# Two-sequence encoder block with latent attention, Fourier mixing and feed-forward layers

A Trainium2 kernel in Tile, and a series of changes to it. Each change is traced through the code, then its result is given.

The kernel runs two sequences of 1024 rows through normalisation with modulation, latent attention beside a Fourier branch, and a feed-forward network. Most large products use operands that `split` divides into a ScalarE copy `hi` and a VectorE residual `lo`, and `mm3` sums three TensorE matmuls of them in PSUM. Intermediates such as `wq_d`, `wo_d` and `lat_d` go through tiles of a DRAM pool between the stages. Tiles with one tag share its `bufs` slots, and a slot passes on once every access to its holder is done, so early weight tiles such as `wq` sit in slots that later activations use. Tile derives the waits from tile accesses, while `issue_after` and `behind()` add issue-order edges on the engine of the instruction they name.

## The inputs

The reference program's inputs, by name, type and shape:

~~~text
x_prompt: float32 [1, 1024, 1024]
x_sample: float32 [1, 1024, 1024]
c_prompt: float32 [1, 1024]
c_sample: float32 [1, 1024]
w_ada: float32 [1, 1024, 6144]
b_ada: float32 [1, 6144]
g_mix: float32 [1, 1024]
w_in: float32 [1, 1024, 960]
g_q_lat: float32 [1, 256]
w_uq: float32 [1, 256, 768]
g_kv_lat: float32 [1, 128]
w_ukv: float32 [1, 128, 1024]
w_four: float32 [1, 8, 64, 64]
w_out: float32 [1, 1024, 1024]
g_ffn: float32 [1, 1024]
w_gate: float32 [1, 1024, 2816]
w_up: float32 [1, 1024, 2816]
w_down: float32 [1, 2816, 1024]
g_final: float32 [1024]
~~~

## The kernel

This version passes the check below. Parts that the changes do not touch are left out, as marked.

~~~python
import functools
import math
from contextlib import ExitStack
import numpy as np
import concourse.bass as bass
import concourse.tile as tile
from concourse import mybir
from concourse.masks import make_identity
from concourse._compat import with_exitstack
F32 = mybir.dt.float32
F32R = mybir.dt.float32r
BF16 = mybir.dt.bfloat16
AF = mybir.ActivationFunctionType
ALU = mybir.AluOpType
AX = mybir.AxisListType
PSUM = bass.MemoryType.PSUM
DRAM = bass.MemoryType.DRAM
P = 128
D = 1024
N = 1024
NC = D // P
HEADS = 4
NOPE = 128
ROPE = 64
VD = 128
QL = 256
KVL = 128
DZ = QL + KVL + ROPE
G = 8
GD = 64
NOUT = 6
VALS = 18
FF = 2816
NF = FF // P
EPS = 1e-6
SCALE = 1.0 / math.sqrt(NOPE + ROPE)
NCOS = 256
NNYQ = 24
NZC = NCOS + NNYQ
NZS = 256
NCS = NZC + NZS
NY2 = 2 * NNYQ
ZOW = 4
NTE = 258
NT = 514
@with_exitstack
def hybrid_encoder_kernel(ctx: ExitStack, tc: tile.TileContext, a: dict):
    nc = tc.nc
    here = {}
    def rd(t):
        return t.bitcast(F32)
    def split(hi, lo, src):
        here["a"] = nc.scalar.copy(hi, src).ins
        here["v"] = nc.vector.tensor_tensor(out=lo, in0=src, in1=rd(hi), op=ALU.subtract).ins
    def first(early, late):
        tc.add_manual_dep(late, early.name, mybir.DependencyInfo(mybir.DependencyClass.NoSync, mybir.DependencyReason.DATA),
                          reason="order")
    def behind():
        st = ExitStack()
        st.enter_context(tc.issue_after(here["a"]))
        st.enter_context(tc.issue_after(here["v"]))
        return st
    def mm3(out, lh, ll, rh, rl, first, last, cont=False):
        nc.tensor.matmul(out, lh, rh, start=first, stop=False, skip_group_check=cont)
        nc.tensor.matmul(out, lh, rl, start=False, stop=False, skip_group_check=cont)
        nc.tensor.matmul(out, ll, rh, start=False, stop=last, skip_group_check=cont)
    const = ctx.enter_context(tc.tile_pool(name="const", bufs=1))
    tiny = ctx.enter_context(tc.tile_pool(name="tiny", bufs=4))
    dram = ctx.enter_context(tc.tile_pool(name="dram", bufs=1, space=DRAM))
    ident = const.tile([P, P], F32, name="ident")
    make_identity(nc, ident)
    identr = const.tile([P, P], F32R, name="identr")
    nc.vector.tensor_copy(identr, ident)
    mhalf = const.tile([P, 2], F32, name="mhalf")
    nc.gpsimd.memset(mhalf, -0.5)
    cmask = const.tile([P, 8], F32, name="cmask")
    const.tile([P, 8], F32, name="phase")
    nc.sync.dma_start(cmask, a["cmask"])
    def rstd(ms, n, rest=None):
        v = tiny.tile([P, 2], F32, name="rs_v")[:, :n]
        y = tiny.tile([P, 2], F32, name="rs_y")[:, :n]
        w = tiny.tile([P, 2], F32, name="rs_w")[:, :n]
        r = tiny.tile([P, 2], F32, name="rs_r")[:, :n]
# ... lines 84 to 93 left out
    s1 = [const.tile([P, NC], F32, name=f"s1_{s}") for s in range(2)]
    sh1 = [const.tile([P, NC], F32, name=f"sh1_{s}") for s in range(2)]
    s2 = [const.tile([P, NC], F32, name=f"s2_{s}") for s in range(2)]
    sh2 = [const.tile([P, NC], F32, name=f"sh2_{s}") for s in range(2)]
    ga_d = dram.tile([P, 512], F32, name="ga_d")
    sc_d = dram.tile([P, NC, 32], F32, name="sc_d")
    wq_d = dram.tile([P, 2, 768], F32, name="wq_d")
    wo_d = dram.tile([P, 4, D], F32, name="wo_d")
    wm_d = [dram.tile([P, 4, D], F32, name=f"wm_d{s}") for s in range(2)]
    wn_d = dram.tile([NY2, D], F32, name="wn_d")
    hc_d = [dram.tile([P, 4, 4, 512], F32, name=f"hc_d{s}") for s in range(2)]
    lat_d = [[dram.tile([P, 4, N], F32, name=f"lat_d{s}{i}") for i in range(2)] for s in range(2)]
    ckv_d = [[dram.tile([P, 8, KVL], F32, name=f"ckv_d{s}{i}") for i in range(2)] for s in range(2)]
    fo_d = [dram.tile([N, D], F32, name=f"fo_d{s}") for s in range(2)]
    x2_d = [dram.tile([N, D], F32, name=f"x2_d{s}") for s in range(2)]
    s_d = [dram.tile([7, NF // 2, P, 512], F32, name=f"s_d{s}") for s in range(2)]
    t_d = dram.tile([4, NF // 2, P, 512], F32, name="t_d")
    h2_d = [dram.tile([P, NC, N], F32, name=f"h2_d{s}") for s in range(2)]
    xs = [a["x0"], a["x1"]]
    ys = [a["y0"], a["y1"]]
    def sub(out, x, y, eng):
        return eng.tensor_tensor(out=out, in0=x, in1=y, op=ALU.subtract).ins
    def add(out, x, y, eng):
        return eng.tensor_tensor(out=out, in0=x, in1=y, op=ALU.add).ins
    def rows(j, u):
        return slice(512 * u + P * j, 512 * u + P * j + P)
    def mod_vecs(mr, bank, bT, gT, bcol, gi, sv, shv):
# ... lines 121 to 123 left out
        for s in range(2):
            for j in range(2):
# ... lines 126 to 128 left out
                nc.vector.tensor_tensor(
                    out=sv[s][:, 4 * j : 4 * j + 4], in0=pt[:, :, 64 + 32 * j + s],
                    in1=bT[:, bcol + 8 + 4 * j : bcol + 12 + 4 * j], op=ALU.add)
            nc.vector.scalar_tensor_tensor(out=sv[s], in0=sv[s], scalar=1.0, in1=gT[:, gi, :], op0=ALU.add, op1=ALU.mult)
    zpool = ExitStack()
    zp = zpool.enter_context(tc.tile_pool(name="zp", bufs=1, side="right", reuse_waits="tile"))
    zc = [zp.tile([P, 4, NZC], F32, name=f"zc{s}") for s in range(2)]
    zs = [zp.tile([P, 4, NZS], F32, name=f"zs{s}") for s in range(2)]
    zo = [zp.tile([ZOW, NZC], F32, name="zo"), zp.tile([1, NZC], F32, name="zo1")]
    with ExitStack() as st:
        p1b = st.enter_context(ExitStack())
        w2 = p1b.enter_context(tc.tile_pool(name="p1b", bufs=1, side="right", reuse_waits="tile"))
        w = st.enter_context(tc.tile_pool(name="p1", bufs=1, reuse_waits="tile"))
        pp = st.enter_context(tc.tile_pool(name="p1_ps", bufs=8, space=PSUM, reuse_waits="tile"))
        def bank():
            return pp.tile([P, 512], F32, tag="b", name="bank")
        def xtile():
            return w2.tile([P, D], F32, tag="x", name="xt", bufs=4)
        def stile(name):
            return w.tile([P, 512], F32, tag="sk", name=name, bufs=3)
        wuqT = w.tile([P, HEADS, QL], F32, tag="hh0", name="wuqT")
        wq = w.tile([P, 2, 768], F32, tag="hl1", name="wq")
        w.tile([P, 40], F32, name="phase_wz")
        wz_h = w.tile([P, NC, DZ], F32R, name="wz_h")
        wz_l = w.tile([P, NC, DZ], F32R, name="wz_l")
        wcs_h = w.tile([P, NC, NCS], F32R, name="wcs_h")
        wcs_l = w.tile([P, NC, NCS], F32R, name="wcs_l")
        ropec = w.tile([P, 8, ROPE], F32, name="ropec")
        ropes = w.tile([P, 8, ROPE], F32, name="ropes")
        c2 = w.tile([P, P], F32, name="c2")
        lw = w.tile([P, 4, P], F32, name="lw")
        zoc = [w.tile([P, NC, ZOW], F32R, name=f"zoc{i}") for i in range(2)]
        cT = w.tile([P, NC, 2], F32, name="cT")
        scT = w.tile([P, NC, 32], F32, name="scT")
        bT = w.tile([P, 48], F32, name="bT")
        gT = w.tile([P, 2, NC], F32, name="gT")
# ... lines 165 to 169 left out
        def wada_tile():
            return w2.tile([P, 4, 512], F32, tag="wada", name="wada", bufs=2)
# ... lines 172 to 178 left out
        def mod_mm(key, c, wt):
            if c == 0:
                mods[key] = bank()
            for j in range(4):
                nc.tensor.matmul(
                    mods[key][32 * j : 32 * j + 32, :], scT[:, c, :], wt[:, j, :], start=(c == 0), stop=(c == NC - 1))
        def mod_row(key):
            mr = stile("modrow")
            nc.vector.tensor_copy(mr, mods.pop(key))
            return mr
        def fold_loads():
            wukT = w.tile([P, HEADS, KVL], F32, tag="lh", name="wukT", bufs=2)
            nc.sync.dma_start(wukT, a["wukT"])
            nc.sync.dma_start(wuqT, a["wuqT"])
            gkvr = w.tile([P, KVL], F32, tag="t1", name="gkvr", bufs=2)
            nc.sync.dma_start(gkvr, a["gkvr"].partition_broadcast(P))
            gq = w.tile([P, 3], F32, name="gq")
            nc.sync.dma_start(gq, a["gq"])
            return wukT, gkvr, gq
        def fold_q(wukT, gkvr, gq):
            for h in range(HEADS):
                ps = bank().rearrange("p (a b) -> p a b", a=4)
                for c in range(2):
                    nc.tensor.matmul(ps[:, c, :], wuqT[:, h, c * P : (c + 1) * P], wukT[:, h, :], start=True, stop=True)
                    nc.vector.scalar_tensor_tensor(
                        out=wq[:, c, h * P : (h + 1) * P], in0=ps[:, c, :], scalar=gq[:, c : c + 1], in1=gkvr,
                        op0=ALU.mult, op1=ALU.mult)
        def wo_load(i, t):
            nc.sync.dma_start(t, a["w_out"][2 * i * P : 2 * (i + 1) * P, :].rearrange("(b p) n -> p b n", p=P))
            return t
        def fold_out(h, wo2, wuvT, gq):
            for g in range(2):
                gs = slice(512 * g, 512 * g + 512)
                ps = bank()
                nc.tensor.matmul(ps, wuvT[:, h, :], wo2[:, h % 2, gs], start=True, stop=True)
                so = stile("so")
                nc.vector.tensor_scalar(out=so, in0=ps, scalar1=gq[:, 2:3], scalar2=None, op0=ALU.mult)
                nc.sync.dma_start(wo_d[:, h, gs], so)
        def fold_pe(wpe, gq):
            for c in range(2):
                nc.vector.tensor_scalar(
                    out=wq[:, c, 512:768], in0=wpe[:, c, :], scalar1=gq[:, c : c + 1], scalar2=None, op0=ALU.mult)
            nc.sync.dma_start(wq_d, wq)
        def small_weights():
            w4 = w.tile([P, 4, 2, GD], F32, tag="gah0", name="w4")
            nc.sync.dma_start(w4, a["w4"])
            for b in range(2):
                pr = slice(64 * b, 64 * b + 64)
                for k, op in enumerate((ALU.add, ALU.subtract)):
                    nc.vector.tensor_tensor(out=lw[pr, :, 64 * k + 32 * b : 64 * k + 32 * b + 32], in0=w4[pr, :, 0, 0:32],
                                            in1=w4[pr, :, 1, 0:32], op=op)
                nc.vector.tensor_copy(lw[pr, :, 64 + 32 * b], w4[pr, :, 0, 32])
        def extras():
            cols1 = [(2 * D, D), (5 * D, D)]
            wo2 = wo_load(1, wada_tile().rearrange("p a b -> p (a b)").rearrange("p (a b) -> p a b", a=2))
            yield
            fold_out(2, wo2, wuvT, gq)
            wt = mod_load(0, cols1, wada_tile())
            yield
            fold_out(3, wo2, wuvT, gq)
            yield
            wo4 = []
# ... lines 241 to 250 left out
            with behind():
                small_weights()
# ... lines 253 to 257 left out
            for g in range(2):
                gs = slice(512 * g, 512 * g + 512)
                ga = [w.tile([P, 512], F32, tag=f"gah{s}", name="gah") for s in range(2)]
# ... lines 261 to 263 left out
                for c in range(4):
# ... lines 265 to 269 left out
                    for s in range(2):
                        so = stile("so")
                        nc.vector.tensor_tensor(out=so, in0=ps, in1=ga[s], op=ALU.mult)
                        nc.sync.dma_start(wm_d[s][:, c, gs], so)
                        if k == 1:
                            nc.sync.dma_start(
                                wn_d[NNYQ * s : NNYQ * s + NNYQ, gs].rearrange("(k r) n -> r k n", k=3)[4 * i : 4 * i + 4],
                                so[0:97:32, :].unsqueeze(1).broadcast_to([4, 3, 512]))
                    if c % 2 == 1:
                        yield
            yield
        def wz_load(i, t):
            t = t[:, : 4 * DZ].rearrange("p (a b) -> p a b", a=4)
            nc.sync.dma_start(t, a["wz"][:, i : i + 4, :])
            return t
        def wz_split(i, t):
            for b in range(0, 4, 2):
                split(wz_h[:, i + b : i + b + 2, :], wz_l[:, i + b : i + b + 2, :], t[:, b : b + 2, :])
# ... lines 288 to 303 left out
        def x_load(k):
            s, j = pairs[k]
            st1["x", k] = [xtile() for _ in range(2)]
            for u in range(2):
                nc.sync.dma_start(st1["x", k][u], xs[s][rows(j, u), :])
        def norm(k):
            if ("x", k) not in st1:
                x_load(k)
            ms = tiny.tile([P, 2], F32, name="ms")
            xt = st1["x", k]
            for u in range(2):
                t = xt[u]
                jk = w.tile([P, D], BF16, tag="junk", name="junk", bufs=1)
                nc.scalar.activation(jk, t, AF.Square, scale=1.0 / 32.0, accum_out=ms[:, u : u + 1])
            r = rstd(ms, 2)
            for u in range(2):
                nc.vector.tensor_scalar(out=xt[u], in0=xt[u], scalar1=r[:, u : u + 1], scalar2=None, op0=ALU.mult)
        def flip(k, g):
            s, j = pairs[k]
            if g == 0:
                st1["hf", k] = w2.tile([P, NC, 2, P], F32, tag="hf", name="hf", bufs=1)
                st1["hh", k] = w.tile([P, NC, 2, P], F32R, tag=f"hh{k % 2}", name="hh")
                st1["hl", k] = w.tile([P, NC, 2, P], F32R, tag=f"hl{k % 2}", name="hl")
            hf, xt = st1["hf", k], st1["x", k]
            pt = bank().rearrange("p (c u t) -> p c u t", c=2, u=2)
            for c in range(2):
                for u in range(2):
                    cc = 2 * g + c
                    nc.tensor.transpose(pt[:, c, u, :], xt[u][:, cc * P : (cc + 1) * P], ident)
            for c in range(2):
                cc = 2 * g + c
                sc, sh = s1[s][:, cc : cc + 1], sh1[s][:, cc : cc + 1]
                if k == 0 and c == 1:
                    nc.vector.tensor_scalar(out=hf[:, cc], in0=pt[:, c], scalar1=sc, scalar2=sh, op0=ALU.mult, op1=ALU.add)
                else:
                    nc.scalar.activation(hf[:, cc], pt[:, c], AF.Identity, bias=sh, scale=sc)
            gs = slice(2 * g, 2 * g + 2)
            split(st1["hh", k][:, gs], st1["hl", k][:, gs], hf[:, gs])
        def evenodd(k, i):
            hf = st1["hf", k] if i == 0 else st1.pop(("hf", k))
            f = w.tile([P, NC, P], F32, tag="eo", name="eo", bufs=1)
            fh = w.tile([P, NC, P], F32R, tag=f"eoh{i}", name="eoh", bufs=1)
            fl = w.tile([P, NC, P], F32R, tag=f"eol{i}", name="eol", bufs=1)
            for g in range(2):
                gs = slice(4 * g, 4 * g + 4)
                nc.gpsimd.tensor_tensor(out=f[:, gs], in0=hf[:, gs, 0, :], in1=hf[:, gs, 1, :], op=(ALU.add, ALU.subtract)[i])
                split(fh[:, gs], fl[:, gs], f[:, gs])
            st1["eo", k, i] = (fh, fl)
        def zproj(k, u):
            s, j = pairs[k]
            hh, hl_ = st1["hh", k], st1["hl", k]
            ti = 4 * u + j
            pz = bank()
            for c in range(NC):
                mm3(pz[:, :DZ], hh[:, c, u, :], hl_[:, c, u, :], wz_h[:, c, :], wz_l[:, c, :], c == 0, c == NC - 1)
            jk = w.tile([P, D], BF16, tag="junk", name="junk", bufs=1)
            mz = tiny.tile([P, 2], F32, name="mz")
            nc.scalar.activation(jk[:, :QL], pz[:, :QL], AF.Square, scale=1.0 / 16.0, accum_out=mz[:, 0:1])
            here["sq"] = nc.scalar.activation(jk[:, QL : QL + KVL], pz[:, QL : QL + KVL], AF.Square,
                                              scale=1.0 / math.sqrt(KVL), accum_out=mz[:, 1:2]).ins
            rz = rstd(mz, 2)
            sk = stile("lat")
            kp = pz[:, QL + KVL : DZ]
            t1 = w.tile([P, 2 * ROPE], F32, tag="t1", name="t1", bufs=2)
            nc.vector.tensor_tensor(out=t1[:, :64], in0=kp, in1=ropec[:, ti, :], op=ALU.mult)
            nc.vector.tensor_tensor(out=t1[:, 64:96], in0=kp[:, 32:], in1=ropes[:, ti, :32], op=ALU.mult)
            nc.vector.tensor_tensor(out=t1[:, 96:], in0=kp[:, :32], in1=ropes[:, ti, 32:], op=ALU.mult)
            for d in range(2):
                nc.gpsimd.tensor_tensor(out=sk[:, 384 + 64 * d : 448 + 64 * d], in0=t1[:, :64], in1=t1[:, 64:], op=ALU.add)
            nc.vector.tensor_scalar(out=sk[:, :QL], in0=pz[:, :QL], scalar1=rz[:, 0:1], scalar2=None, op0=ALU.mult)
            nc.vector.tensor_scalar(out=sk[:, QL : QL + KVL], in0=pz[:, QL : QL + KVL], scalar1=rz[:, 1:2],
                                    scalar2=None, op0=ALU.mult)
            kv = w.tile([P, 2, KVL], F32R, tag="kv", name="kv", bufs=2)
            split(kv[:, 0, :], kv[:, 1, :], sk[:, QL : QL + KVL])
            for i in range(2):
                nc.sync.dma_start(ckv_d[s][i][:, ti, :], rd(kv[:, i, :]))
            st1["sk", k, u] = sk
        def latents(k, u):
            s, j = pairs[k]
            ti = 4 * u + j
            sk = st1.pop(("sk", k, u))
            pl = bank()
            for c in range(4):
                nc.tensor.transpose(pl[:, c * P : (c + 1) * P], sk[:, c * P : (c + 1) * P], ident)
            lh = w.tile([P, 512], F32R, tag="lh", name="lh", bufs=2)
            ll = w.tile([P, 512], F32R, tag="ll", name="ll", bufs=2)
            split(lh, ll, pl)
            for i, t in enumerate((lh, ll)):
                nc.sync.dma_start(lat_d[s][i][:, :, ti * P : ti * P + P], rd(t).rearrange("p (a b) -> p a b", a=4))
        def fourier_in(k, i):
# ... lines 394 to 423 left out
        def wide(tag, shape=(P, 4, 512)):
            return (w2 if tag == "hf" else w).tile(list(shape), F32, tag=tag, name="wide")
        cols0 = [(0, 2048)]
        def chunk(c, tag=None):
            return mod_load(c, cols0, wada_tile() if tag is None else wide(tag))
        def wf_load(q):
            t = w.tile([P, 4, 256], F32, tag=("eoh0", "eol0", "eoh1", "eol1")[q], name="wf", bufs=1)
            nc.sync.dma_start(t, a["wfT"][:, :, 256 * q : 256 * q + 256])
            return t
        fq = fold_loads()
        gq = fq[2]
        nc.sync.dma_start(c2, a["c2"])
        ch = {0: chunk(0), 1: chunk(1), 2: chunk(2, "hh1"), 3: chunk(3, "hl0")}
        wf = [wf_load(q) for q in range(2)]
        x_load(0)
        nc.sync.dma_start(bT, a["bT"])
        nc.sync.dma_start(gT, a["gT"])
        fold_q(*fq)
        nc.gpsimd.memset(lw, 0.0)
# ... lines 443 to 448 left out
        mod_mm(0, 3, ch[3])
        ch[6] = chunk(6, "hl0")
        wz0 = wz_load(0, wide("hf", (P, 4 * 512)))
        norm(0)
# ... lines 453 to 463 left out
        wpe = w.tile([P, 2, HEADS * ROPE], F32, tag="lh", name="wpe", bufs=2)
        nc.sync.dma_start(wpe, a["wpe"])
        wuvT = w.tile([P, HEADS, KVL], F32, tag="gah1", name="wuvT")
        nc.sync.dma_start(wuvT, a["wuvT"])
        wo2 = wo_load(0, wada_tile().rearrange("p a b -> p (a b)").rearrange("p (a b) -> p a b", a=2))
        mod_mm(0, 6, ch[6])
        wz_split(0, wz0)
        mod_mm(0, 7, ch[7])
        mod_vecs(mod_row(0), bank, bT, gT, 0, 0, s1, sh1)
        for g in range(2):
            flip(0, g)
        with behind():
            wz_split(4, wz1)
        for g in range(2, 4):
            flip(0, g)
        evenodd(0, 0)
        with behind():
            fold_pe(wpe, gq)
# ... lines 482 to 486 left out
        def pair(k, also=None):
# ... lines 488 to 493 left out
            if also is not None:
                with tc.issue_after(here["sq"]):
                    also(1)
            if 0 < k < nk - 1:
# ... lines 498 to 501 left out
            if k == 0:
                fold_out(0, wo2, wuvT, gq)
                flip(k + 1, 0)
                flip(k + 1, 1)
                fold_out(1, wo2, wuvT, gq)
            if k < nk - 1:
                latents(k, 0)
# ... lines 509 to 532 left out
        wr = P2.enter_context(tc.tile_pool(name="praw", bufs=1, side="right", reuse_waits="tile"))
        tb = [[None] * 2, [None] * 2]
        zh = {}
        def zsplit(s):
            z = [[wr.tile([P, 4, NCOS], F32R, tag=f"z{k}{i}", name=f"zh{k}{i}", bufs=1) for i in range(2)]
                 for k in range(2)]
            od = [wr.tile([P, NCOS], F32R, tag=f"zo{i}", name=f"zod{i}", bufs=1) for i in range(2)]
# ... lines 540 to 549 left out
        def raw_tile(name):
            return wr.tile([P, NT], F32, tag="raw", name=name, bufs=5)
# ... lines 552 to 559 left out
        tb[0] = [wr.tile([P, 2, NT], F32R, name=f"tb0{i}") for i in range(2)]
        tm = wr.tile([P, NTE], F32R, name="tm")
        pair(nk - 1, zpart)
        with tc.issue_after(here["sq"]):
            for c in range(2):
                split(tb[0][0][:, c, :], tb[0][1][:, c, :], raws[0, c])
            nc.scalar.copy(tm, raws[2, 0][:, :NTE])
    S = {}
    def add_x(i):
# ... lines 569 to 571 left out
        pc = tiny.tile([P, 1], F32, name="pc")
        place = nc.gpsimd.tensor_tensor(out=pc, in0=S["rr"], in1=S["rr"], op=ALU.add).ins
        with tc.issue_after(place):
            nc.gpsimd.dma_start(fo_d[s][bs, gs], xs[s][bs, gs], accum_op=ALU.add)
    def half(name):
        return e.tile([P, 512], F32, tag="hv", name=name, bufs=2)
    def load_seq(s, lat):
        ckv = [e.tile([P, 8, KVL], F32R, tag=f"ckv{i}", name=f"ckv{i}", bufs=1) for i in range(2)]
# ... lines 580 to 584 left out
    def load_q(s, b):
        ql = [e.tile([P, 2, 256], F32R, tag=f"ql{i}", name=f"ql{i}", bufs=2) for i in range(2)]
        for i in range(2):
            nc.sync.dma_start(rd(ql[i]), lat_d[s][i][:, 0:2, 256 * b : 256 * b + 256])
        S["q", s, b] = ql
    def sk_tile():
        return e.tile([P, HEADS, P], F32R, tag="sk", name="qsk", bufs=2)
    def qp_tile():
        return e.tile([P, HEADS, P], F32R, tag="qp", name="qp", bufs=4)
    def qa_tiles():
        return [e.tile([P, 256], F32R, tag=f"qa{i}", name=f"qa{i}", bufs=3) for i in range(2)]
    def rope_q(s, b, u, bankf):
# ... lines 597 to 600 left out
        for c in range(2):
            mm3(pq[:, :256], ql[0][:, c, us], ql[1][:, c, us], wq_h[:, c, 512:], wq_l[:, c, 512:], c == 0, c == 1)
        pv = pq[:, :256].rearrange("p (h r) -> p h r", h=HEADS)
        t1 = half("qt1").rearrange("p (k h r) -> p k h r", k=2, h=HEADS)
        cb = rc[:, ti : ti + 1, :].broadcast_to([P, HEADS, ROPE])
        sb = rs[:, ti : ti + 1, :].broadcast_to([P, HEADS, ROPE])
        nc.vector.tensor_tensor(out=t1[:, 0], in0=pv, in1=cb, op=ALU.mult)
        nc.vector.tensor_tensor(out=t1[:, 1, :, :32], in0=pv[:, :, 32:], in1=sb[:, :, :32], op=ALU.mult)
# ... lines 609 to 614 left out
    def rope_flip(s, b, u, pt):
        sk = S.pop(("sk", s, b, u))
        for h in range(HEADS):
            nc.tensor.transpose(pt[:, h, :], sk[:, h, :], identr)
        qp = qp_tile()
        nc.scalar.copy(qp, rd(pt))
        S["qp", s, b, u] = qp
# ... lines 622 to 630 left out
    def stage3_loads():
        wq_h = e.tile([P, 2, 768], F32R, name="wq_h")
        wq_l = e.tile([P, 2, 768], F32R, name="wq_l")
        half("hv")
        rc = e.tile([P, 8, ROPE], F32, name="rc")
        rs = e.tile([P, 8, ROPE], F32, name="rs")
        lat = [e.tile([P, 2, N], F32R, tag=f"lat0{i}", name=f"lat0{i}") for i in range(2)]
        sk_tile()
        load_q(0, 0)
        for c in range(2):
            wqr = e.tile([P, 768], F32, tag=f"ckv{c}", name="wqr", bufs=1)
            nc.sync.dma_start(wqr, wq_d[:, c])
            split(wq_h[:, c, 512:768], wq_l[:, c, 512:768], wqr[:, 512:768])
            split(wq_h[:, c, 0:512], wq_l[:, c, 0:512], wqr[:, 0:512])
# ... lines 645 to 649 left out
    with ExitStack() as st:
        early = st.enter_context(ExitStack())
        wa = early.enter_context(tc.tile_pool(name="p2a", bufs=1, reuse_waits="tile"))
        w = st.enter_context(tc.tile_pool(name="p2", bufs=1, side="right", reuse_waits="tile"))
        pp = st.enter_context(tc.tile_pool(name="p2_ps", bufs=8, space=PSUM, reuse_waits="tile"))
        def bank2():
            return pp.tile([P, 512], F32, tag="b", name="bank")
        wms = {}
        zn = [wa.tile([P, 4, NY2], F32R, name=f"zn{i}") for i in range(2)]
        zno = [wa.tile([P, NY2], F32R, name=f"zno{i}") for i in range(2)]
        An = [w.tile([P, 2, 2], F32R, name=f"An{i}") for i in range(2)]
        nyn = w.tile([P, 2], F32R, name="nyn")
        nyt = w.tile([P, 512], F32R, name="ny")
# ... lines 663 to 673 left out
        def dft(s):
            z, od = zh.pop(s)
            A = [w.tile([P, 2, 512], F32R, tag=f"A{i}", name=f"A{i}", bufs=1) for i in range(2)]
            B = [w.tile([P, 2, 512], F32R, tag=f"B{i}", name=f"B{i}", bufs=1) for i in range(2)]
            pe, po = {}, {}
            def parts(q):
                if q == 2:
                    return zn, zno
                sl = slice(P * q, P * q + P)
                return [z[0][i][:, :, sl] for i in range(2)], [od[i][:, sl] for i in range(2)]
# ... lines 684 to 697 left out
            def cos_out(q):
                for o, v in ((0, pe[q]), (256, po[q])):
                    split(A[0][:, q, o : o + 256], A[1][:, q, o : o + 256], v[:, :256])
                split(An[0][:, q, :], An[1][:, q, :], pe[q][:, 256:NTE])
            def nyq_out():
                m = NY2
                ah = w.tile([P, 512], F32R, tag="ed0", name="nyh", bufs=3)
                al = w.tile([P, 512], F32, tag="ed1", name="nyl", bufs=3)
                bh = tiny.tile([P, 2], F32R, tag="pc", name="nybh")
                bl = tiny.tile([P, 2], F32, tag="pc", name="nybl")
# ... lines 708 to 734 left out
        def prep_wm(s, g):
            gs = slice(512 * g, 512 * g + 512)
            wm = [w.tile([P, 4, 512], F32R, tag=f"wm{g}{i}", name=f"wm{g}{i}", bufs=1) for i in range(2)]
# ... lines 738 to 746 left out
            wn = w.tile([P, 512], F32R, tag=f"wn{g}", name="wn", bufs=1)
            wnr = w.tile([P, 512], F32, tag="wnr", name="wnr", bufs=1)
            wnh = w.tile([P, 512], F32R, tag="wnh", name="wnh", bufs=1)
# ... lines 750 to 756 left out
        def fourier_out(s, ABn, j, g):
# ... lines 758 to 767 left out
            ea = w.tile([P, 512], F32, tag="ea", name="ea", bufs=3)
            nc.scalar.copy(ea, pa)
            ed = [w.tile([P, 512], F32, tag=f"ed{u}", name="ed", bufs=3) for u in range(2)]
# ... lines 771 to 780 left out
        tb[1] = [wa.tile([P, 2, 512], F32R, name=f"tb1{i}") for i in range(2)]
# ... lines 782 to 790 left out
        scT = wa.tile([P, NC, 32], F32, name="scT2")
        nc.sync.dma_start(scT, sc_d)
        bT = wa.tile([P, 48], F32, name="bT2")
        nc.sync.dma_start(bT, a["bT"])
        gT = wa.tile([P, 2, NC], F32, name="gT2")
        nc.sync.dma_start(gT, a["gT"])
        chunks = {}
        def mod2(c):
# ... lines 799 to 806 left out
        def mod2_load(c):
            chunks[c] = wa.tile([P, 4, 512], F32, tag="wada2", name="wada2", bufs=4)
            nc.sync.dma_start(chunks[c], a["w_ada"][c * P : (c + 1) * P, 3 * D : 3 * D + 2048].rearrange("p (j n) -> p j n", n=512))
        for c in range(4):
            mod2_load(c)
        for s in range(2):
            for n in range(8):
# ... lines 814 to 818 left out
                if s == 1 and n == 7:
                    for u in range(2):
                        rope_flip(0, 0, u, pp.tile([P, 512], F32R, tag="b", name="pqt").rearrange("p (a b) -> p a b", a=4))
# ... lines 822 to 829 left out
                if s == 1 and n == 0:
                    mod_vecs(mr, bank2, bT, gT, 24, 1, s2, sh2)
                    early.close()
                    E3 = ExitStack()
                    e = E3.enter_context(tc.tile_pool(name="p3e", bufs=1, side="left", reuse_waits="tile"))
                    wq_h, wq_l, rc, rs = stage3_loads()
                    with tc.issue_after(here["a"]):
                        nc.scalar.activation(tiny.tile([P, 1], F32, tag="pc", name="warm"), cmask[:, 0:1], AF.Exp)
            if s == 0:
                mr = wa.tile([P, 512], F32, name="modrow2")
# ... lines 840 to 845 left out
    tl = tail.enter_context(tc.tile_pool(name="p4", bufs=1, side="right", reuse_waits="tile"))
    tl_ps = tail.enter_context(tc.tile_pool(name="p4_ps", bufs=1, space=PSUM, side="right", reuse_waits="tile"))
    wv = [tl.tile([P, HEADS, D], F32R, tag=f"wv{i}", name=f"wv{i}") for i in range(2)]
    def gbank():
        return tl_ps.tile([P, 512], F32, tag="g", name="gb", bufs=2)
    def tbank(name, dt=F32):
        return tl_ps.tile([P, 4, P], dt, tag="t", name=name, bufs=2)
    def out_load(s, b, u):
        r0 = (2 * b + u) * P
        x2 = tl.tile([P, D], F32, tag="x2", name="x2", bufs=2)
        nc.sync.dma_start(x2, fo_d[s][r0 : r0 + P, :])
        S["x2", s, b, u] = x2
    def out_proj(s, b, u, g):
# ... lines 859 to 861 left out
        pm = gbank()
        for h in range(HEADS):
            mm3(pm, o[0][:, h, us], o[1][:, h, us], wv[0][:, h, gs], wv[1][:, h, gs], h == 0, h == HEADS - 1)
        here["v"] = nc.vector.tensor_tensor(out=x2[:, gs], in0=x2[:, gs], in1=pm, op=ALU.add).ins
    def norm2(s, b, u, pool, later=False):
# ... lines 867 to 869 left out
        ms = tiny.tile([P, 2], F32, name="ms2")
        xn = pool.tile([P, D], F32, tag="xn", name="xn", bufs=1)
        sq = nc.scalar.activation(xn, x2, AF.Square, scale=1.0 / 32.0, accum_out=ms[:, 0:1]).ins
        r = rstd(ms[:, 0:1], 1)
        S["xn", s, b, u] = xn
        def scale():
            here["n"] = sq, nc.vector.tensor_scalar(out=xn, in0=x2, scalar1=r[:, 0:1], scalar2=None, op0=ALU.mult).ins
        if later:
            S["scale"] = scale
        else:
            scale()
    def flip_h(s, b, u):
        r0 = (2 * b + u) * P
        xn = S.pop(("xn", s, b, u))
        for g in range(2):
            ht = tl.tile([P, 4, P], F32, tag="ht", name="ht", bufs=2)
# ... lines 886 to 903 left out
    with ExitStack() as st:
        w = st.enter_context(tc.tile_pool(name="p3", bufs=1, side="right", reuse_waits="tile"))
        pp = st.enter_context(tc.tile_pool(name="p3_ps", bufs=1, space=PSUM, reuse_waits="tile"))
        st.enter_context(E3)
        def scores(s, b, h, u):
# ... lines 909 to 911 left out
            ps = pp.tile([P, N], F32, tag="s", name="ps_s", bufs=2)
# ... lines 913 to 920 left out
            mx = tiny.tile([P, 1], F32, name="mx")
            nb = tiny.tile([P, 1], F32, name="nb")
            sm = tiny.tile([P, 1], F32, name="sm")
            rr = tiny.tile([P, 1], F32, name="rr")
            nc.vector.tensor_reduce(out=mx, in_=ps, axis=AX.X, op=ALU.max)
            here["nb"] = nc.vector.tensor_scalar(out=nb, in0=mx, scalar1=-SCALE, scalar2=None, op0=ALU.mult).ins
            p = w.tile([P, N], F32, tag="p", name="p", bufs=3)
# ... lines 928 to 932 left out
        def flip_p(s, b, h, u):
            p = S.pop(("p", s, b, h, u))
            if h % 2 == 0 and u == 0:
                S["pt", s, b, h // 2] = [[w.tile([P, 4, 4, P], F32R, tag=f"pt{k}{g}", name=f"pt{k}{g}", bufs=1) for k in range(2)]
# ... lines 937 to 944 left out
        def values(s, b, q):
            ckv = S[s][1]
            pts = S.pop(("pt", s, b, q))
            if q == 0:
                S["o", s, b] = [tl.tile([P, HEADS, 256], F32R, tag=f"o{i}", name=f"o{i}b{s}{b}", bufs=3) for i in range(2)]
# ... lines 950 to 954 left out
            split(o[0], o[1], po)
        items = [(s, b, h, u) for s in range(2) for b in range(4) for h in range(HEADS) for u in range(2)]
        nit = len(items)
        def gate_half(s, g):
            S["ga"] = e.tile([P, 512], F32, tag="gah", name="gah")
            nc.sync.dma_start(S["ga"], ga_d[32 * g + s, :].partition_broadcast(P))
        def comb_h(s, c):
            A = e.tile([P, 4, 512], F32, tag="lat00", name="hca")
            B = e.tile([P, 4, 512], F32, tag="lat01", name="hcb")
            for i in range(2):
                nc.sync.dma_start(A[:, 2 * i : 2 * i + 2, :], h2_d[s][:, c + 4 * i, :].rearrange("p (a b) -> p a b", a=2))
            a11, a21, a12, a22 = (A[:, i, :] for i in range(4))
            with tc.issue_after(here["p"]):
                add(B[:, 0, :], a21, a22, nc.gpsimd)
                sub(B[:, 1, :], B[:, 0, :], a11, nc.gpsimd)
# ... lines 970 to 972 left out
        def wv_load(s, g):
            gs = slice(512 * g, 512 * g + 512)
            raw4 = (w if s == 0 else e).tile([P, 4, 512], F32, tag=f"lat{1 - s}{g}", name="wvr4")
            for h in range(HEADS):
                raw = raw4[:, h, :]
                nc.sync.dma_start(raw, wo_d[:, h, gs])
                nc.gpsimd.tensor_tensor(out=raw, in0=raw, in1=S["ga"], op=ALU.mult)
                S["wv", h, g] = raw
        def wv_split(i):
            h, g = i % 4, i // 4
            gs = slice(512 * g, 512 * g + 512)
            with tc.issue_after(here["nb"]), tc.issue_after(here["exp"]):
                split(wv[0][:, h, gs], wv[1][:, h, gs], S.pop(("wv", h, g)))
        todo = {k: [] for k in range(nit)}
# ... lines 987 to 1000 left out
        for k in range(nit + 4):
# ... lines 1002 to 1008 left out
            if k < nit:
                s, b, h, u = items[k]
                scores(s, b, h, u)
                if "scale" in S:
                    with tc.issue_after(here["nb"]):
                        S.pop("scale")()
                if k == nit - 1:
                    with tc.issue_after(here["exp"]):
                        nc.scalar.activation(tiny.tile([P, 1], F32, tag="pc", name="warm"), cmask[:, 0:1], AF.Silu)
                nxt = items[k + 8 - k % 8] if k + 8 - k % 8 < nit else None
                i = k % 8
                if nxt is not None:
                    if i == 0:
                        load_q(*nxt[:2])
                    if i == 3 and nxt[1] == 0:
                        load_seq(nxt[0], [w.tile([P, 2, N], F32R, tag=f"lat1{i}", name=f"lat1{i}") for i in range(2)])
# ... lines 1025 to 1043 left out
    with ExitStack() as st:
        w = st.enter_context(tc.tile_pool(name="p5", bufs=1, reuse_waits="tile"))
        HK = (0, 5, 1, 6, 4, 3, 2)
        HSRC = {0: (0, 0), 1: (4, 0), 3: (4, 1), 4: 0, 5: 1, 6: 2, 2: 3}
        HSTAGE = (("H20", "H21", "H30", "H31", "H20", "H21", "X0"), ("H20", "H21", "H30", "H31", "H30", "H20", None))
        def quad(tag, dt=F32):
            return w.tile([P, 4, 512], dt, tag=tag, name=tag, bufs=1)
        def prep_h(H, s, n):
# ... lines 1052 to 1067 left out
            for i in range(ahead):
                load(i)
                if s == 0 and i == 0:
                    S["rgu"] = w.tile([P, 2, 1024], F32, tag="X0", name="rgu0", bufs=1)
# ... lines 1072 to 1089 left out
        def x3_load():
            X1 = quad("X1").rearrange("p a b -> p (a b)")
            for u in range(2):
                xn = X1[:, D * u : D * u + D]
                x2 = tl.tile([P, D], F32, tag="o0", name="x3", bufs=3) if u == 0 else xn
# ... lines 1095 to 1105 left out
        def norm3(u, jk=None):
            x2 = S.pop(("x2", 1, 3, u))
            nc.gpsimd.dma_start(x2_d[1][(6 + u) * P : (7 + u) * P, :], x2)
            ms = tiny.tile([P, 2], F32, name="ms2")
            if jk is None:
                jk = tl.tile([P, D], BF16, tag="ht", name="jk", bufs=2)
# ... lines 1112 to 1114 left out
            def scale():
                nc.vector.tensor_scalar(out=xn, in0=x2, scalar1=r[:, 0:1], scalar2=None, op0=ALU.mult)
# ... lines 1117 to 1132 left out
        H = {}
        xb = tail.enter_context(tc.tile_pool(name="p4x", bufs=1, side="right", reuse_waits="tile"))
# ... lines 1135 to 1137 left out
        after_a, after_v = S.pop("tail")
        with tc.issue_after(after_a), tc.issue_after(after_v):
            next(prep)
            next(prep)
# ... lines 1142 to 1145 left out
            first(here["a"], S.pop(("tail", 7)))
        with tc.issue_after(S.pop(("tail", 4))):
            w0 = sums_w([r[:, 0, :512], r[:, 0, 512:], r[:, 1, :512], r[:, 1, 512:]], lambda i: wc[:, i, :], nc.vector)
            first(here["s"], S["tail", 3])
            with tc.issue_after(S.pop(("tail", 3))):
                next(prep)
                next(prep)
# ... lines 1153 to 1155 left out
        def prep_step(n):
            with tc.issue_after(here["v"]):
                for _ in range(n):
                    next(prep, None)
        for n in range(4):
# ... lines 1161 to 1163 left out
            if n == 2:
                fw = [tl.tile([P, 2, 512], F32R, tag=f"o{i}", name=f"fw{i}", bufs=3) for i in range(2)]
# ... lines 1166 to 1175 left out
        w5 = st.enter_context(tc.tile_pool(name="p5b", bufs=1, side="right", reuse_waits="tile"))
        pp = st.enter_context(tc.tile_pool(name="p5_ps", bufs=8, space=PSUM, reuse_waits="tile"))
        def bank():
            return pp.tile([P, 512], F32, tag="b", name="bank")
        def val():
            return w5.tile([P, 512], F32, tag="v", name="val", bufs=VALS)
        def hl(v):
            h = w5.tile([P, 512], F32R, tag="wh", name="wh", bufs=8)
            if "gf" not in S:
                S["gf"] = w5.tile([P, D], F32, name="gf")
                w5.tile([P, 2, 512], F32, tag="ga", name="tdb", bufs=1)
            l = w5.tile([P, 512], F32R, tag="wl", name="wl", bufs=8)
# ... lines 1188 to 1192 left out
        for s in range(2):
            def combos(n, first=False):
# ... lines 1195 to 1200 left out
                r = w.tile([P, 2, 1024], F32, tag=f"X{n % 2}", name="rgu", bufs=1)
# ... lines 1202 to 1215 left out
            def down_combos(f):
                wd_ = a["w_down"]
                b1 = w5.tile([P, 2, 512], F32, tag="ga", name="tdb", bufs=1)
# ... lines 1219 to 1234 left out
            def prod(ps, k, wt, first):
                wh, wl = wt
                for c in range(4):
                    cs = slice(c * P, c * P + P)
                    mm3(ps, wh[:, cs], wl[:, cs], H[k][0][:, c, :], H[k][1][:, c, :], first and c == 0, c == 3, not first)
            def store_s(k, fi, v, eng):
                eng.dma_start(s_d[s][k, fi], v)
# ... lines 1242 to 1263 left out
            A = {}
            late = None
            for n, f in enumerate(order):
# ... lines 1267 to 1276 left out
                def step(j, ps, k, first, src=src):
# ... lines 1278 to 1280 left out
                    if s == 0 and n == 1 and j + 2 < 7:
                        cur.append(hl(S["w1"][j + 2]))
                    with ExitStack() as after:
                        if j == 1:
                            after.enter_context(tc.issue_after(here["p1"]))
                        nxt.append(hl(src[j]))
                    if s == 0 and n == 1 and j == 4:
# ... lines 1288 to 1290 left out
                def then(j, src=src):
                    if not opening:
                        if pending and j in (1, 3):
                            with tc.issue_after(here["u"]):
                                pending.pop(0)()
                        return
# ... lines 1297 to 1347 left out
                if n % 2 == 1:
                    late = (n // 2, A)
                    A = {}
                wts = nxt
            put_s(*late)
            ga = w5.tile([P, D], F32, tag="ga", name="ga2", bufs=1)
# ... lines 1354 to 1363 left out
                def load(f):
                    raw[f] = quad(("H21", "H31")[f % 2])
                    nc.sync.dma_start(raw[f][:, 0, :], s_d[1][2, f])
                    nc.sync.dma_start(raw[f][:, 1, :], bsrc(2, f))
# ... lines 1368 to 1383 left out
            def put_next(f):
                next(prep1, None)
            wd = a["w_down"]
            def bsrc(k, f):
                r1 = slice(f * P, f * P + P)
                r2 = slice((f + NF // 2) * P, (f + NF // 2) * P + P)
                return {0: wd[r1, :512], 1: wd[r2, :512], 2: wd[r2, 512:], 3: t_d[0, f], 4: t_d[1, f], 5: t_d[2, f], 6: t_d[3, f]}[k]
            def prod2(ps, k, first, last, hook=None):
                for f in range(NF // 2):
                    if f % 2 == 0:
                        raw2 = w.tile([P, 2, 2, 512], F32, tag=f"X{f // 2 % 2}", name="draw", bufs=1)
# ... lines 1395 to 1412 left out
            def first_squares(half, t, v):
                m[half, t] = tiny.tile([P, 2], F32, name=f"ms_{half}")
                me[half, t] = tiny.tile([P, 1], F32, name=f"me_{half}")
# ... lines 1416 to 1418 left out
            def last_part(half, t, v, g, ps, z, m=m, me=me, ga=ga):
                nc.vector.tensor_tensor(out=z, in0=ps, in1=ga[:, 512 * g : 512 * g + 512], op=ALU.mult)
                add(v, v, z, nc.vector)
                nc.scalar.activation(z, v, AF.Square, scale=1.0 / 32.0, accum_out=m[half, t][:, 1:2])
                return rstd(m[half, t][:, 1:2], 1, me[half, t])
            def rows_out(v0, v1, half, g, ps, s=s, last_part=last_part):
                rr = {}
                def scale(t):
                    for j, v in enumerate((v0[t], v1[t])):
                        nc.vector.scalar_tensor_tensor(out=v, in0=v, scalar=rr[t][:, 0:1], in1=gf[:, 512 * j : 512 * j + 512],
                                                       op0=ALU.mult, op1=ALU.mult)
# ... lines 1430 to 1451 left out
            X = [bank() for _ in range(4)]
            Y = [bank() for _ in range(4)]
# ... lines 1454 to 1469 left out
            Z = [bank() for _ in range(4)]
            def early0(t):
                resid(u2[t], t, (0, 1), None)
                first_squares(0, t, c11[t])
            def early1(t):
                add(u3[t], Z[t], u3[t], nc.vector)
                resid(u3[t], t, (1, 1), None)
            def early2(t):
                first_squares(1, t, u3[t])
                if s == 1:
                    nc.vector.tensor_tensor(out=c11[t], in0=c11[t], in1=gf[:, :512], op=ALU.mult)
# ... lines 1481 to 1502 left out
            def first_combos(f):
                if f == NF // 2 - 2:
                    S["w0"] = combos(0)
# ... lines 1506 to 1508 left out
            X = Y = Z = None
            H = Hn
# ... lines 1511 to 1592 left out
def kernel(**inputs):
# ... lines 1594 to 1598 left out
    for name, arr in {**_layout(inputs), **_constants()}.items():
        arrays[f"in_{name}_dram"] = arr
        aps[name] = nc.dram_tensor(f"in_{name}_dram", arr.shape, mybir.dt.from_np(arr.dtype), kind="ExternalInput").ap()
    for i in range(2):
        aps[f"y{i}"] = nc.dram_tensor(f"out_{i}_dram", (N, D), F32, kind="ExternalOutput").ap()
# ... lines 1604 to 1609 left out
~~~

## The check

Each version is built for the chip and then run in the instruction-level simulator with its race detector on. The run must end, and the outputs must be finite and agree with the reference within bounds. A version can fail by a data race (a PSUM bank conflict among them), a semaphore race, a deadlock, NaN or inf, wrong values, a read of memory that it has not written, or a refusal by the build. The simulator fills memory that was never written with NaN and refuses most reads of bytes that still belong to an earlier tile. Tile gives a tile its slot at its first write; tiles of one tag take their slots in the order in which the code first writes them, while other ready work may be reordered; a deadlock over slots is found when the kernel is built.

## Change 1, to the kernel above

~~~diff
--- before.py
+++ after.py
@@ -213,12 +213,12 @@
                 nc.tensor.matmul(ps, wuvT[:, h, :], wo2[:, h % 2, gs], start=True, stop=True)
                 so = stile("so")
                 nc.vector.tensor_scalar(out=so, in0=ps, scalar1=gq[:, 2:3], scalar2=None, op0=ALU.mult)
-                nc.sync.dma_start(wo_d[:, h, gs], so)
+                (nc.gpsimd if h < 2 else nc.sync).dma_start(wo_d[:, h, gs], so)
         def fold_pe(wpe, gq):
             for c in range(2):
                 nc.vector.tensor_scalar(
                     out=wq[:, c, 512:768], in0=wpe[:, c, :], scalar1=gq[:, c : c + 1], scalar2=None, op0=ALU.mult)
-            nc.sync.dma_start(wq_d, wq)
+            nc.gpsimd.dma_start(wq_d, wq)
         def small_weights():
             w4 = w.tile([P, 4, 2, GD], F32, tag="gah0", name="w4")
             nc.sync.dma_start(w4, a["w4"])
@@ -248,8 +248,7 @@
                 mod_mm(1, c, wt)
                 wt = nxt
                 yield
-            with behind():
-                small_weights()
+            small_weights()
             mr = mod_row(1)
             add(mr, mr, bga, nc.vector)
             nc.sync.dma_start(ga_d, mr)
@@ -461,11 +460,11 @@
         nc.sync.dma_start(ropec, a["ropec"])
         nc.sync.dma_start(ropes, a["ropes"])
         x_load(1)
-        wpe = w.tile([P, 2, HEADS * ROPE], F32, tag="lh", name="wpe", bufs=2)
-        nc.sync.dma_start(wpe, a["wpe"])
         wuvT = w.tile([P, HEADS, KVL], F32, tag="gah1", name="wuvT")
         nc.sync.dma_start(wuvT, a["wuvT"])
         wo2 = wo_load(0, wada_tile().rearrange("p a b -> p (a b)").rearrange("p (a b) -> p a b", a=2))
+        wpe = w.tile([P, 2, HEADS * ROPE], F32, tag="lh", name="wpe", bufs=2)
+        nc.sync.dma_start(wpe, a["wpe"])
         mod_mm(0, 6, ch[6])
         wz_split(0, wz0)
         mod_mm(0, 7, ch[7])
@@ -477,8 +476,6 @@
         for g in range(2, 4):
             flip(0, g)
         evenodd(0, 0)
-        with behind():
-            fold_pe(wpe, gq)
         zproj(0, 0)
         norm(1)
         evenodd(0, 1)
@@ -504,6 +501,8 @@
                 flip(k + 1, 0)
                 flip(k + 1, 1)
                 fold_out(1, wo2, wuvT, gq)
+                with tc.issue_after(here["sq"]):
+                    fold_pe(wpe, gq)
             if k < nk - 1:
                 latents(k, 0)
             if k + 1 < nk:
~~~

The change puts the `wq_d` store and two heads' `wo_d` stores on the GpSimd queue, unwraps `small_weights`, loads `wpe` later, and moves `fold_pe` into `pair` under `issue_after(here["sq"])`. Two things are to be checked: whether `wq` can release `hl1` to `flip(1, 0)` with no cycle of waits, and whether every read of `wq_d` and `wo_d` waits for the stores now on GpSimd.

`hl1` has one slot, which `wq` takes in `fold_q`, where eight VectorE instructions write it. Its remaining accesses are the two `tensor_scalar` instructions of `fold_pe` and the store. `here["sq"]` is a ScalarE activation, and `issue_after` adds edges only to instructions on that engine; `fold_pe` has VectorE and GpSimd instructions, so it gets none. It needs `wpe`, which loads into the second of two `lh` slots, and `gq`, nothing of `flip(1, 0)`. While the subtract that first writes `hl` lacks its slot, `fold_pe` is ready, runs and frees `wq`. No circle forms.

`wq_d` and `wo_d` are tiles of the pool `dram`, so Tile makes the loads in `stage3_loads` and `wv_load` wait for the stores to the same bytes, on either queue. The Trainium skill, "DMA: Bandwidth & Descriptors", says that a full completion count means all data has landed, for software-generated DMAs too. Heads 0 and 1 and heads 2 and 3 fill disjoint slices of `wo_d`.

Unwrapping `small_weights` removes issue order only; its accesses to `w4` and `lw` keep their data dependencies.

Verdict: it passes the check.

Result: the version passed the check.

## Change 2, to the kernel above

~~~diff
--- before.py
+++ after.py
@@ -461,11 +461,11 @@
         nc.sync.dma_start(ropec, a["ropec"])
         nc.sync.dma_start(ropes, a["ropes"])
         x_load(1)
-        wpe = w.tile([P, 2, HEADS * ROPE], F32, tag="lh", name="wpe", bufs=2)
-        nc.sync.dma_start(wpe, a["wpe"])
         wuvT = w.tile([P, HEADS, KVL], F32, tag="gah1", name="wuvT")
         nc.sync.dma_start(wuvT, a["wuvT"])
         wo2 = wo_load(0, wada_tile().rearrange("p a b -> p (a b)").rearrange("p (a b) -> p a b", a=2))
+        wpe = w.tile([P, 2, HEADS * ROPE], F32, tag="lh", name="wpe", bufs=2)
+        nc.sync.dma_start(wpe, a["wpe"])
         mod_mm(0, 6, ch[6])
         wz_split(0, wz0)
         mod_mm(0, 7, ch[7])
@@ -477,8 +477,6 @@
         for g in range(2, 4):
             flip(0, g)
         evenodd(0, 0)
-        with behind():
-            fold_pe(wpe, gq)
         zproj(0, 0)
         norm(1)
         evenodd(0, 1)
@@ -504,6 +502,8 @@
                 flip(k + 1, 0)
                 flip(k + 1, 1)
                 fold_out(1, wo2, wuvT, gq)
+                with behind():
+                    fold_pe(wpe, gq)
             if k < nk - 1:
                 latents(k, 0)
             if k + 1 < nk:
~~~

The load of `wpe` moves below those of `wuvT` and `wo2`, and the only printed `fold_pe` call moves from after `evenodd(0, 0)` to after `fold_out(1, ...)` in `pair`, still under `behind()`. Two things are to be checked: whether the instructions `behind()` names there can issue before `wq` releases `hl1`, and whether `wpe` keeps its `lh` slot until `fold_pe` has read it.

`behind()` reads `here["a"]` and `here["v"]` when it is entered. `flip(k + 1, 1)` at `k == 0` set them last, in its `split`; `fold_out` sets neither. So `here["v"]` is the VectorE subtract that writes chunks 2 and 3 of `st1["hl", 1]`, a tile of tag `hl1`. That tag has one slot, and `wq` has held it since `fold_q`. The release of `wq` waits for every access to it, including the two `tensor_scalar` writes of `fold_pe` and the store into `wq_d`.

Those two writes are VectorE instructions, so `behind()` puts them after the subtract. The subtract waits for `hl1`; `hl1` waits for the release of `wq`; the release waits for `fold_pe`; `fold_pe` waits for the subtract. The subtract of `flip(1, 0)`, first to write `hl`, stands at the same slot, and nothing in the circle can issue.

`lh` has two slots, for `wukT` and `wpe`. `fold_pe` is traced before `latents(k, 0)`, and its reads hold `wpe` in place, so this slot is kept. The build deadlocks on `hl1`.

Verdict: it deadlocks.

Result: the version deadlocked.

~~~text
DeadlockException: Deadlock detected!
Tile hl_584 (needed by I-593, InstTensorTensor from kernel.py::54) is waiting for a slot of tag 'hl1' of pool 'p1' (bufs=1); all of that tag's slots are held by wq_128.
Tile hf_825 (needed by I-833, InstActivation from kernel.py::339) is waiting for a slot of tag 'hf' (without tag= or offset=, a tile's tag is its name) of pool 'p1b' (bufs=1); all of that tag's slots are held by hf_582.
Tile xt_1050 (needed by I-1052, InstDMACopy from kernel.py::308) is waiting for a slot of tag 'x' of pool 'p1b' (bufs=4); all of that tag's slots are held by xt_513, xt_514, xt_768, xt_769.
If the tiles on a line above must be live at the same time, raise bufs= for their tag or give some of them another tag.
  line 1604, in kernel: with _tile.TileContext(nc) as tc:
~~~

## Change 3, to the kernel above

~~~diff
--- before.py
+++ after.py
@@ -129,7 +129,8 @@
                 nc.vector.tensor_tensor(
                     out=sv[s][:, 4 * j : 4 * j + 4], in0=pt[:, :, 64 + 32 * j + s],
                     in1=bT[:, bcol + 8 + 4 * j : bcol + 12 + 4 * j], op=ALU.add)
-            nc.vector.scalar_tensor_tensor(out=sv[s], in0=sv[s], scalar=1.0, in1=gT[:, gi, :], op0=ALU.add, op1=ALU.mult)
+            nc.vector.tensor_scalar(out=sv[s], in0=sv[s], scalar1=1.0, scalar2=None, op0=ALU.add)
+            nc.vector.tensor_tensor(out=sv[s], in0=sv[s], in1=gT[:, gi, :], op=ALU.mult)
     zpool = ExitStack()
     zp = zpool.enter_context(tc.tile_pool(name="zp", bufs=1, side="right", reuse_waits="tile"))
     zc = [zp.tile([P, 4, NZC], F32, name=f"zc{s}") for s in range(2)]
@@ -147,7 +148,7 @@
         def stile(name):
             return w.tile([P, 512], F32, tag="sk", name=name, bufs=3)
         wuqT = w.tile([P, HEADS, QL], F32, tag="hh0", name="wuqT")
-        wq = w.tile([P, 2, 768], F32, tag="hl1", name="wq")
+        wq = w.tile([P, 2, 768], F32, tag="hl0", name="wq")
         w.tile([P, 40], F32, name="phase_wz")
         wz_h = w.tile([P, NC, DZ], F32R, name="wz_h")
         wz_l = w.tile([P, NC, DZ], F32R, name="wz_l")
~~~

The last step of `mod_vecs` becomes an in-place add of 1.0 followed by a multiply by `gT`, and `wq` takes the tag `hl0` in place of `hl1`. Two things are to be checked: whether the two instructions leave in `sv[s]` the value the single one left, and whether `wq` can release `hl0` before the next `hl0` tiles, `ch[6]` and the `hl` of `flip(0, 0)`, are first written.

The removed instruction computes `(sv[s] + 1.0) * gT[:, gi, :]` on a `[P, 8]` fp32 tile. The new pair does the same add in place and then the same multiply, and the Trainium skill, "VectorE: DVE Perf Modes", gives fp32 as the engine's internal format. Both touch `sv[s]`, so Tile orders the second behind the first. The value is unchanged.

`hl0` has one slot. In the order of first writes its first tiles are `ch[3]`, then `wq` in `fold_q`, then `ch[6]`, then the `hl` of `flip(0, 0)`. The load of `ch[6]` therefore waits for the release of `wq`, and that waits for `fold_pe` and its store.

`fold_pe` stands under `behind()` after `evenodd(0, 0)`, so its VectorE writes follow the last subtract there. That subtract reads `f`, made from `hf`, which `flip(0, 2)` and `flip(0, 3)` write using `s1` and `sh1`. `mod_vecs(mod_row(0), ...)` makes those from the bank that `mod_mm(0, 6, ch[6])` accumulates into. That matmul needs the load of `ch[6]`. The circle is closed over one slot, and the build deadlocks.

Verdict: it deadlocks.

Result: the version deadlocked.

~~~text
DeadlockException: Deadlock detected!
Tile wide_220 (needed by I-221, InstDMACopy from kernel.py::176) is waiting for a slot of tag 'hl0' of pool 'p1' (bufs=1); all of that tag's slots are held by wq_128.
Tile xt_518 (needed by I-520, InstDMACopy from kernel.py::309) is waiting for a slot of tag 'x' of pool 'p1b' (bufs=4); all of that tag's slots are held by xt_168, xt_169, xt_343, xt_344.
Tile wada_522 (needed by I-523, InstDMACopy from kernel.py::208) is waiting for a slot of tag 'wada' (without tag= or offset=, a tile's tag is its name) of pool 'p1b' (bufs=2); all of that tag's slots are held by wada_289, wada_351.
If the tiles on a line above must be live at the same time, raise bufs= for their tag or give some of them another tag.
  line 1605, in kernel: with _tile.TileContext(nc) as tc:
~~~
